# A change to a kernel

A Trainium2 kernel in raw Bass. Each change is traced through the code before it is run; then its result is given, and at the end why.

## The inputs

From the reference program:

~~~python
D_MODEL = 1024
BATCH = 1
SEQ = 256
DEPTH = 1
DEC_BATCH = 8
DEC_SEQ = 8
PAST_LEN = 2048
PAGE_SIZE = 128
SSD_D_INNER = D_MODEL
SSD_HEADDIM = 64
SSD_HEADS = SSD_D_INNER // SSD_HEADDIM
SSD_GROUPS = 2
SSD_STATE = 128
SSD_CONV = 4
SSD_CHUNK = 128
SSD_CONV_DIM = SSD_D_INNER + 2 * SSD_GROUPS * SSD_STATE
S5_WIDTH = D_MODEL
S5_GROUP = 16
S5_GROUPS = S5_WIDTH // S5_GROUP
S5_STATE = 64
IN_PROJ_SPLITS = (
    SSD_D_INNER,
    SSD_D_INNER + SSD_CONV_DIM,
    SSD_D_INNER + SSD_CONV_DIM + SSD_HEADS,
    SSD_D_INNER + SSD_CONV_DIM + SSD_HEADS + S5_WIDTH,
    SSD_D_INNER + SSD_CONV_DIM + SSD_HEADS + S5_WIDTH + D_MODEL,
)
IN_PROJ_DIM = SSD_D_INNER + SSD_CONV_DIM + SSD_HEADS + S5_WIDTH + 2 * D_MODEL
MEM_LEN = 256
MEM_HEADS = 4
MEM_HEAD_DIM = D_MODEL // MEM_HEADS
MOE_GROUPS = 4
MOE_EXPERTS_PER_GROUP = 8
MOE_TOP_K = 2
MOE_D_FF = D_MODEL // 2
NORM_EPS = 1e-6
kernel_name = 'hybrid_ssd_s5_memxattn_hmoe_step'
~~~

The reference program's inputs, by name, type and shape:

~~~text
x_prompt: float32 [1, 256, 1024]
x_sample: float32 [8, 8, 1024]
state_conv: float32 [1, 8, 3, 1536]
state_ssd: float32 [1, 8, 16, 64, 128]
state_s5_re: float32 [1, 8, 64, 64]
state_s5_im: float32 [1, 8, 64, 64]
cache_mem_k: float32 [1, 8, 256, 4, 256]
cache_mem_v: float32 [1, 8, 256, 4, 256]
mem_prompt: float32 [1, 256, 1024]
norm_mix_g: float32 [1, 1024]
w_in: float32 [1, 1024, 5648]
conv_w: float32 [1, 4, 1536]
conv_b: float32 [1, 1536]
ssd_dt_bias: float32 [1, 16]
ssd_a_log: float32 [1, 16]
ssd_d: float32 [1, 16]
ssd_norm_g: float32 [1, 1024]
w_ssd_branch: float32 [1, 1024, 1024]
s5_lambda_re: float32 [1, 64, 64]
s5_lambda_im: float32 [1, 64, 64]
s5_log_step: float32 [1, 64]
s5_b_re: float32 [1, 64, 64, 16]
s5_b_im: float32 [1, 64, 64, 16]
s5_c_re: float32 [1, 64, 16, 64]
s5_c_im: float32 [1, 64, 16, 64]
s5_d: float32 [1, 1024]
w_glu: float32 [1, 1024, 2048]
b_glu: float32 [1, 2048]
w_mix_out: float32 [1, 1024, 1024]
norm_mem_q_g: float32 [1, 1024]
norm_mem_kv_g: float32 [1, 1024]
w_mem_q: float32 [1, 1024, 1024]
w_mem_k: float32 [1, 1024, 1024]
w_mem_v: float32 [1, 1024, 1024]
w_mem_o: float32 [1, 1024, 1024]
norm_ffn_g: float32 [1, 1024]
w_router_group: float32 [1, 1024, 4]
b_router_group: float32 [1, 4]
w_router_expert: float32 [1, 1024, 32]
b_router_expert: float32 [1, 32]
w_exp_gate: float32 [1, 4, 8, 1024, 512]
w_exp_up: float32 [1, 4, 8, 1024, 512]
w_exp_down: float32 [1, 4, 8, 512, 1024]
norm_final_g: float32 [1024]
~~~

## The kernel

This version passes the check below. Parts that the changes do not touch are left out, as marked.

~~~python
from contextlib import ExitStack
import concourse.bass as bass
from concourse import mybir
F32 = mybir.dt.float32
F32R = mybir.dt.float32r
I32 = mybir.dt.int32
ACT = mybir.ActivationFunctionType
ALU = mybir.AluOpType
AX = mybir.AxisListType
P = 128
D = 1024
KT = D // P
NP, NS = 256, 64
T = NP + NS
NB, LS = 8, 8
# ... lines 16 to 28 left out
BLK = 512
CH = 2048
RAW = 16
EX = 4
NQ = NG * NE // EX
ES = P // EX
PHASE = ("U0", "U1", "U2", "U3", "E0", "E1")
UNIT = {}
# ... lines 37 to 41 left out
NU = len(UNIT)
NCH = EX * NU
# ... lines 44 to 61 left out
USE = {e: (SB[n % 4], n // 4) for n, e in enumerate(SIDE)}
# ... lines 63 to 66 left out
Q = LS
NCK = T // Q
PCK = NP // Q
HST = NST // 2
COL = {"z": 0, "xbc": D, "dt": D + CD, "u5": D + CD + HEADS, "ga": D + CD + HEADS + D, "gb": D + CD + HEADS + 2 * D}
V_MIX, V_SSD, V_Q, V_KV, V_FFN, V_D5, V_GLU, V_CW, V_CB = 0, 8, 16, 24, 32, 40, 48, 64, 112
BLOCKS = (
    [(f"u5{i}", "w_in", COL["u5"] + BLK * i) for i in range(2)]
    + [(f"mk{i}", "w_mem_k", BLK * i) for i in range(2)]
    + [(f"mv{i}", "w_mem_v", BLK * i) for i in range(2)]
    + [(f"xbc{i}", "w_in", COL["xbc"] + BLK * i) for i in range(3)]
    + [(f"z{i}", "w_in", COL["z"] + BLK * i) for i in range(2)]
    + [(f"ga{i}", "w_in", COL["ga"] + BLK * i) for i in range(2)]
    + [("gb0", "w_in", COL["gb"])]
    + [(f"sb{i}", "w_ssd_branch", BLK * i) for i in range(2)]
    + [("gb1", "w_in", COL["gb"] + BLK)]
    + [("gv0", "w_glu", 0), ("gg0", "w_glu", D), ("gv1", "w_glu", BLK), ("gg1", "w_glu", D + BLK)]
    + [(f"mx{i}", "w_mix_out", BLK * i) for i in range(2)]
    + [(f"q{i}", "w_mem_q", BLK * i) for i in range(2)]
    + [(f"o{i}", "w_mem_o", BLK * i) for i in range(2)]
# ... lines 87 to 91 left out
for _name, _, _ in BLOCKS[SPLIT0:]:
# ... lines 93 to 101 left out
def plan():
# ... lines 103 to 143 left out
    j += [f"mx3{NC - 1}", "q0", "fq6", "fq7", "q1", "rsb"] + [f"q{m}" for m in range(2, KT)]
# ... lines 145 to 162 left out
PLAN = plan()
RB = 6
BANK = {job: (n % RB, n // RB) for n, job in enumerate(PLAN)}
assert len(BANK) == len(PLAN)
LAST = {f"{kind}{i}": f"{kind}{4 * i + 3}" for kind, n in (("u5", 2), ("xbc", 3), ("mk", 2)) for i in range(n)}
LAST.update({f"mv{i}": f"mv{2 * i + 1}" for i in range(2)})
SEMS = (
    "ld_par ld_x ld_mem ld_small ld_s5 ld_b ld_st0 ld_st1 ld_st2 ld_st3 ld_k0 ld_k1 ld_k2 ld_v0 ld_v1 ld_v2 ld_h ld_fin "
# ... lines 171 to 177 stand in the diff
def layer(nc, a, o):
    ctx = ExitStack()
    with ctx:
        def sb(name, shape, dt=F32):
            return ctx.enter_context(nc.sbuf_tensor(name, shape, dt))
        def sem(name):
            return ctx.enter_context(nc.semaphore(name))
        ring_at = (nc.sbuf_base + 31) // 32 * 32
# ... lines 186 to 212 left out
        ones = sb("ones", [P, P])
        upto = sb("upto", [P, P])
        before = sb("before", [P, P])
# ... lines 216 to 236 left out
        g2 = sb("g2", [P, KT])
# ... lines 238 to 240 left out
        rs1 = sb("rs1", [P, 5])
        rs = sb("rs", [P, 5])
        comb = sb("comb", [P, NC, NE])
        np_i = sb("np_i", [P, 1], I32)
        win = sb("win", [P, 10])
        ranks = sb("ranks", [P, ES])
        psum = [ctx.enter_context(nc.psum_tensor(f"bank{i}", [P, 512], F32)) for i in range(8)]
        s = {n: sem(n) for n in SEMS}
# ... lines 249 to 255 stand in the diff
            b, turn = BANK[job]
            eng.wait_ge(full[b], turn + 1)
        def done(eng, job):
            b, turn = BANK[job]
            eng.wait_ge(free[b], turn + 1)
        def emptied(ins, job):
            ins.then_inc(free[BANK[job][0]], 1)
        def loads(n):
# ... lines 264 to 270 left out
        xt = r(0, NC, D)
# ... lines 272 to 274 left out
        vm = w(7168, 2, D)
        xn = [w(5120, D), w(6144, D)]
        st_nat = w(7168, 2, 2, P)
        cv_nat = w(7680, CD)
        junk = w(11264, D)
# ... lines 280 to 292 left out
        memraw = view(ring[:, 21504:23552], (2, D))
# ... lines 294 to 314 left out
        kout = w(13056, 2, D)
        s5out = w(15104, 6, P)
        ncout = w(16128, CD)
        xdt = r(0, NC, D)
        wx = r(3072, NC, D)
# ... lines 320 to 322 left out
        s0T = r(11264, D)
        hl = r(8192, D)
# ... lines 325 to 339 left out
        mrg = w(15616, KT, T)
# ... lines 341 to 343 left out
        h = w(20736, NC, D)
# ... lines 345 to 348 left out
        hn_hi, hn_lo = op(18176), op(0)
        yb_hi, yb_lo = op(9216), op(13056)
        u5_hi, u5_lo = (view(ops[at][:, :], (Q, KT, NCK)) for at in (13056, 2560))
        mrg_hi, mrg_lo = op(0), op(15616)
        q_hi, q_lo = op(18176), op(13056)
        ao_hi, ao_lo = op(0), op(15360)
        rsb = w(9216, T)
        diag = w(9536, NC, P)
        qT = w(2560, KT, T)
        kv = [view(slots[5], (2, 2, D)), view(ring[:, 8192:12288], (2, 2, D)), w(9216, 2, 2, D)]
# ... lines 359 to 366 left out
        tn = w(0, NC, KT, P)
        tT = w(3072, KT, T)
        xs = [w(3072 + D * i, KT, EX, ES) for i in range(2)]
        sel = [w(8704, NC, EX, ES), w(5120, NC, EX, ES)]
        selw = w(5504, NC, EX, ES)
        lgT = w(6144, T)
# ... lines 373 to 379 left out
        raw = ([work[:, at:at + CH] for at in (9216, 11264)] + [ring[:, at:at + CH] for at in (20480, 22528)]
# ... lines 381 to 388 left out
        fy = [w(1024 * i, D) for i in range(NC)]
        def wblock(name, c0):
            return a[name][0][:, c0:c0 + BLK].rearrange("(k p) n -> p k n", p=P)
# ... lines 392 to 395 left out
        def read_passes(eng, reg):
            eng.wait_ge(s["npass"], 1)
# ... lines 398 to 401 left out
        def _(sp):
# ... lines 403 to 405 left out
            def load_block(n):
                name, weight, c0 = BLOCKS[n]
                m = n - STAT_SLOTS
                if m >= SPLIT0:
                    sp.wait_ge(s["wlo"], 2 * (m - SPLIT0) + 2)
# ... lines 411 to 416 left out
            def small(dst, src, sem_):
                sp.dma_start(dst, src).then_inc(s[sem_], 16)
            def load_memory(b):
                for i, (name, short) in enumerate((("cache_mem_k", "k"), ("cache_mem_v", "v"))):
                    if b >= 3:
                        if i == 0:
                            got(sp, f"kt{b - 3}3")
                        else:
                            sp.wait_ge(s["ob_full"], b - 2)
# ... lines 426 to 445 left out
            small(g2[:, :], a["norm_ffn_g"][0].rearrange("(p k) -> p k", p=P), "ld_small")
# ... lines 447 to 480 left out
            sp.dma_start(gfin[0], g_final[:, 0:BLK].to_broadcast([P, BLK])).then_inc(s["ld_fin"], 16)
            sp.dma_start(gfin[1], g_final[:, BLK:D].to_broadcast([P, BLK])).then_inc(s["ld_fin"], 16)
            for b in range(3, NB):
                load_memory(b)
            sp.sem_inc(s["pass_done"], 1)
            def load_chunk(m):
                kind, i, half = ORDER[m // EX]
                e_ = EX * (i % 2) + m % EX
                if kind == "U":
                    src = a[("w_exp_gate", "w_exp_up")[half // 2]][0, i // 2, e_].rearrange("(p k) f -> p (k f)", p=P)
                else:
# ... lines 492 to 500 stand in the diff
            def left(m):
                if m == 0:
                    sp.wait_ge(s["ob_full"], NB - 2)
                elif m == 2:
                    sp.wait_ge(s["ob_full"], NB - 1)
                elif m == 5:
                    sp.wait_ge(s["ob_full"], NB)
                elif m == 7:
                    sp.wait_ge(s["wlo"], unit_of("o0") + 2)
                elif m == 9:
                    sp.wait_ge(s["wlo"], unit_of("o1") + 2)
# ... lines 512 to 515 left out
            npass = passes(sp)
            with sp.Fori(0, npass) as rr:
                sp.wait_ge(s["pass_done"], rr + 1)
                for m in range(NCH):
                    left(m)
                    if m >= RAW and m % EX == 0:
                        sp.wait_ge(s["unit_done"], rr * NU + ((m - RAW) // EX + 1))
                    load_chunk(m)
                for m in range(EX * LASTU, NCH):
                    load_rest(m)
                read_passes(sp, npass)
# ... lines 527 to 529 left out
        def _(pool):
# ... lines 531 to 538 left out
            for v, c in ((ident, 0.0), (ones, 1.0), (upto, 1.0), (before, 1.0), (half2, 0.0)):
# ... lines 540 to 561 left out
            for k in range(1, 5):
                m = 2 ** k
                new, old = rot[:, :, :, m:2 * m], rot[:, :, :, 0:m]
                er = e[:, 3 + k, 0].unsqueeze(1).unsqueeze(3).to_broadcast([P, 2, NST, m])
                ei = e[:, 3 + k, 1].unsqueeze(1).unsqueeze(3).to_broadcast([P, 2, NST, m])
# ... lines 567 to 570 left out
            q(pool.tensor_copy(rm, s5p[:, 0].unsqueeze(2).to_broadcast([P, NST, PCK])))
# ... lines 572 to 574 left out
            pool.tensor_tensor(wr[:, :, :], wr[:, :, :], vec[:, V_FFN:V_FFN + KT].unsqueeze(2).to_broadcast([P, KT, NG + NG * NE]),
                               ALU.mult).then_inc(s["wrg"], 1)
            done(pool, "s5h")
            done(pool, "hi7")
            l8 = [lpow[:, ri, 0].unsqueeze(1).to_broadcast([P, NB, NST]) for ri in range(2)]
# ... lines 580 to 616 left out
        def _(act):
# ... lines 618 to 622 left out
            def rows(dst, src, sem_):
                act.dma_start(dst, src).then_inc(s[sem_], 16)
# ... lines 625 to 712 left out
            def conv_silu(m):
# ... lines 714 to 716 left out
                src = v[:, 256:344].rearrange("p (b l) -> p b l", b=NB)[:, :, 3:11]
                act.activation(xcT[:, m, NP:T].rearrange("p (b l) -> p b l", b=NB), src, ACT.Silu).then_inc(s["xc"], 1)
# ... lines 719 to 783 left out
            def decay(t):
                for hd in (2 * t, 2 * t + 1):
# ... lines 786 to 789 left out
                    for c in range(NC):
                        cols = slice(P * c, P * c + ROWS[c])
                        ins = act.activation(v[:, cols], bank(job)[:, cols], ACT.Relu, scale=-1.0, bias=csk[:, c, hd:hd + 1])
                    emptied(ins, job)
                for hd in (2 * t, 2 * t + 1):
                    done(act, f"cs{hd}")
                    act.activation(dm[hd % 8], dm[hd % 8], ACT.Exp, scale=-1.0).then_inc(s["csm"], 1)
# ... lines 797 to 801 left out
            def rest_z(m):
                act.wait_ge(s["zf"], m - 2)
                act.activation(zT[:, m], psum[6 + (m - 3) % 2][:, 0:T], ACT.Copy).then_inc(s["ze"], 1)
# ... lines 805 to 815 left out
            def split_unit(u):
                if u < UNITS:
# ... lines 818 to 821 left out
                    act.activation(uhi[u % 2], unit_raw(u), ACT.Copy).then_inc(s["whi"], 1)
# ... lines 823 to 827 left out
            for k in range(KT):
                act.activation(hn_hi[:, k], hnT[:, k], ACT.Copy).then_inc(s["hn_hi"], 1)
# ... lines 830 to 843 left out
            for m in range(KT):
# ... lines 845 to 849 left out
                if m == 6:
                    for k in range(KT):
                        act.wait_ge(s["yn"], k + 1)
                        act.activation(yb_hi[:, k], y[:, k], ACT.Copy).then_inc(s["yb_hi"], 1)
                got(act, f"ga{m}")
                emptied(act.activation(mrg[:, m], bank(f"ga{m}")[:, 0:T], ACT.Tanh, scale=0.5), f"ga{m}")
            def gate_b(m):
                got(act, f"gb{m}")
                emptied(act.activation(thB[m], bank(f"gb{m}")[:, 0:T], ACT.Tanh, scale=0.5), f"gb{m}")
# ... lines 859 to 864 left out
            for m in range(4, KT):
# ... lines 866 to 868 left out
                if m == 4:
                    done(act, "fy7")
                    act.activation(u5_hi, u5T, ACT.Copy).then_inc(s["u5_hi"], 1)
            def merged_hi(m):
                act.wait_ge(s["glu_used"], m + 1)
                act.activation(mrg_hi[:, m], mrg[:, m], ACT.Copy).then_inc(s["mrg_hi"], 1)
            for m in range(KT):
                if m % 4 == 0:
                    if m:
                        act.wait_ge(s["glu_used"], m)
                    for k in range(m, m + 4):
                        if k % 2 == 0:
                            split_unit(unit_of(f"gv{m // 4}") + (k - m) // 2 + 1)
                        got(act, f"gv{k}")
                        emptied(act.activation(by_chunk(val[:, k - m]), bank(f"gv{k}")[:, 0:T].rearrange("p (j c) -> p j c", j=Q), ACT.Identity,
# ... lines 884 to 895 stand in the diff
                done(act, f"{job}{i}{c}")
                act.activation(usq[job][0:R], h[0:R, c, 256 * i:256 * (i + 1)], ACT.Square, accum_out=ssp[0:R, c, i:i + 1]).then_inc(
                    s["ssq"], 1)
                act.wait_ge(s["ssq"], n0 + NC * i + c + 1)
            def rows_hi(k):
                got(act, f"fq{k}")
                act.activation(q_hi[:, k], bank(f"fq{k}")[:, 0:T], ACT.Copy, scale=vec[:, V_Q + k:V_Q + k + 1]).then_inc(
                    s["q_hi"], 1)
# ... lines 904 to 921 left out
            got(act, "rsb")
            emptied(act.activation(rsb, bank("rsb")[:, 0:T], ACT.Copy, scale=1.0 / 16), "rsb")
            def keys(b):
                for i in range(2):
                    got(act, f"kt{b}{2 * i}")
                    if b >= 2 and i == 0:
                        act.wait_ge(s["sb_full"], b - 1)
# ... lines 929 to 934 left out
            def exps(k):
                act.wait_ge(s["nmax"], k + 1)
                emptied(act.activation(pr[k % 2], bank(f"sc{k}")[:, 0:MEM], ACT.Exp, bias=att[:, k % 2, 0:1],
                                       accum_out=att[:, k % 2, 1:2]), f"sc{k}")
            def sample_exps(b):
                act.wait_ge(s["nmax_s"], b + 1)
                act.activation(spr[b % 2], psum[6][:, 0:MEM], ACT.Exp, bias=satt[:, b % 2, 0:1],
                               accum_out=satt[:, b % 2, 1:2]).then_inc(s["pexp_s"], 1)
            def attended(c0, c1):
                act.activation(ao_hi[:, :, c0:c1], aoT[:, :, c0:c1], ACT.Copy).then_inc(s["ao_hi"], 1)
            exps(0)
            sample_exps(0)
            for k in range(NB):
# ... lines 948 to 952 left out
                if k >= 2:
                    act.wait_ge(s["ob_full"], k - 1)
# ... lines 955 to 959 left out
                else:
                    act.wait_ge(s["sb_full"], NB)
# ... lines 962 to 967 left out
            def features(k):
                got(act, f"ft{k}")
                emptied(act.activation(tT[:, k], bank(f"ft{k}")[:, 0:T], ACT.Copy), f"ft{k}")
# ... lines 971 to 984 left out
            act.wait_ge(s["lgT"], 1)
            act.activation(lgT[0:NG + NG * NE], psum[6][0:NG + NG * NE, 0:T], ACT.Copy).then_inc(s["rt_lg"], 1)
            act.wait_ge(s["rsn"], 1)
            for c in range(NC):
                R = ROWS[c]
                act.activation(tn[0:R, c], h[0:R, c].rearrange("p (q k) -> p k q", k=KT), ACT.Copy, scale=rs[0:R, c:c + 1]).then_inc(
                    s["tn"], 1)
            act.wait_ge(s["rt_a"], 1)
            act.activation(rt[:, 2, :, 0:NG], rt[:, 1, :, 0:NG], ACT.Exp).then_inc(s["rt_e"], 1)
            act.wait_ge(s["rt_d"], 1)
            act.activation(rt[:, 12, :, 0:1], rt[:, 11, :, 0:1], ACT.Exp).then_inc(s["rt_x"], 1)
            npass = passes(act)
            with act.Fori(0, npass) as rr:
                def side(item):
                    b, n_ = USE[item]
                    act.wait_ge(s[f"side{b}"], rr * USES[b] + (n_ + 1))
                    return psum[b]
                def taken(ins, item):
                    ins.then_inc(s[f"got{USE[item][0]}"], 1)
                def unit(kind, i, half):
# ... lines 1005 to 1011 stand in the diff
                def gated(i):
                    unit("U", i, 1)
                    if i:
                        act.wait_ge(s["hid"], rr * NQ + i)
                    act.activation(gs, psum[0][:, :], ACT.Silu).then_inc(s["sil"], 1)
                def turned(i):
                    b = side(f"T{i}")
                    taken(act.activation(hhT.rearrange("p j x n -> p (j x n)"), b[:, :], ACT.Copy), f"T{i}")
                def weights_in(i):
                    b = side(f"W{i}")
                    if i >= 2:
                        side(f"S{i - 2}.{2 * NC - 1}")
                    taken(act.activation(wT[i % 2], b[:, 0:T], ACT.Copy), f"W{i}")
                def outputs(i):
                    act.wait_ge(s["half_done"], rr * NQ + (i + 1))
                    if i:
                        side(f"S{i - 1}.{2 * NC - 1}")
                    act.activation(ysb[:, 0:BLK], psum[2][:, :], ACT.Copy).then_inc(s["y_a"], 1)
                act.wait_ge(s["pass_done"], rr + 1)
# ... lines 1031 to 1041 left out
                read_passes(act, npass)
                act.activation(tab[:, :], ones[:, 0:1], ACT.Sqrt)
                for c in range(NC):
                    R = ROWS[c]
                    b, n_ = USE[f"S{NQ - 1}.{2 * c + 1}"]
                    act.wait_ge(s[f"got{b}"], rr * USES[b] + (n_ + 1))
                    act.activation(hsq[0:R], h[0:R, c], ACT.Square, accum_out=ss[0:R, c:c + 1]).then_inc(s["ss_fin"], 1)
                    act.wait_ge(s["ss_fin"], rr * NC + (c + 1))
                act.wait_ge(s["var"], rr + 5)
# ... lines 1051 to 1054 left out
        def _(pe):
            at = [0]
            def take(job):
# ... lines 1058 to 1062 left out
                return psum[b]
# ... lines 1064 to 1070 left out
            def proj(kind, m, src, N):
# ... lines 1072 to 1076 left out
                for k in range(KT):
                    ins = nc.tensor.matmul(b[:, 0:N], wv[:, k, P * (m % 4):P * (m % 4 + 1)], src[:, k, 0:N],
                                           start=(k == 0), stop=(k == KT - 1))
                end(ins, job)
            def proj_tok(job, block_, src, c, R):
                b = take(job)
                wv = blk(block_)
                for k in range(KT):
                    ins = nc.tensor.matmul(b[0:R, :], src[:, k, P * c:P * c + R], wv[:, k, :],
# ... lines 1086 to 1372 left out
            def proj_split(kind, m, hi_, lo_, ready=None):
                job, u = f"{kind}{m}", unit_of(f"{kind}{m // 4}", m % 4 // 2)
                b = take(job)
                pe.wait_ge(s["wlo"], u + 1)
# ... lines 1377 to 1384 left out
            def tok_part(kind, i, c, hi_, lo_, b, k0, k1):
                R, u = ROWS[c], unit_of(f"{kind}0") + i
                pe.wait_ge(s["wlo"], u + 1)
# ... lines 1388 to 1406 left out
            pe.wait_ge(s["yb_lo"], KT)
# ... lines 1408 to 1411 left out
            pe.wait_ge(s["u5_lo"], 1)
# ... lines 1413 to 1422 left out
            pe.wait_ge(s["mrg_lo"], KT - 1)
# ... lines 1424 to 1426 left out
            pe.wait_ge(s["mrg_lo"], KT)
# ... lines 1428 to 1439 left out
            def queries(m, b, k0, k1):
                u = unit_of("q0", 0)
                pe.wait_ge(s["wlo"], u + 1)
                for k in range(k0, k1):
                    pe.wait_ge(s["q_lo"], k + 1)
# ... lines 1445 to 1458 left out
            pe.wait_ge(s["diag"], 1)
# ... lines 1460 to 1483 left out
            def sample_scores(bb):
                for i in range(4):
                    done(pe, f"kt{bb}{i}")
                if bb:
                    pe.wait_ge(s["pexp_s"], bb)
                cols = slice(NP + LS * bb, NP + LS * (bb + 1))
                for hd in range(MH):
                    for k in range(2):
                        ins = nc.tensor.matmul(psum[6][32 * hd:32 * hd + LS, 0:MEM], qT[:, 2 * hd + k, cols],
                                               kbT[bb % 2][:, 2 * hd + k], start=(k == 0), stop=(k == 1))
                ins.then_inc(s["sb_full"], 1)
            def sample_out(bb):
                b = take(f"ot{bb}")
                pe.wait_ge(s["osb"], bb + 1)
# ... lines 1498 to 1502 left out
            pe.wait_ge(s["zeroed"], 1)
            sample_scores(0)
            for k in range(NB):
# ... lines 1506 to 1509 left out
                pe.wait_ge(s["prn"], k + 1)
# ... lines 1511 to 1516 left out
                pe.wait_ge(s["pexp_s"], k + 1)
# ... lines 1518 to 1532 left out
                if k:
                    pe.wait_ge(s["osb"], k)
                for h_ in range(MH):
                    for i in range(2):
                        ins = nc.tensor.matmul(psum[7][32 * h_:32 * h_ + LS, 0:MD], spT[k % 2][:, i, 32 * h_:32 * h_ + LS],
                                               V[:, i, MD * h_:MD * (h_ + 1)], start=(i == 0), stop=(i == 1))
                ins.then_inc(s["ob_full"], 1)
# ... lines 1540 to 1548 left out
            def logits(k):
                done(pe, f"ft{k}")
                if k == 0:
                    pe.wait_ge(s["osb"], NB)
                ins = nc.tensor.matmul(psum[6][0:NG + NG * NE, 0:T], wr[:, k], tT[:, k], start=(k == 0), stop=(k == KT - 1))
                if k == KT - 1:
                    ins.then_inc(s["lgT"], 1)
            pe.wait_ge(s["wrg"], 1)
            for i in range(4):
                for c in range(NC):
                    if i == 0:
                        pe.wait_ge(s["ao_lo"], c + 1)
# ... lines 1561 to 1565 left out
                    tok_split("o", i, c, ao_hi, ao_lo)
# ... lines 1567 to 1573 left out
            logits(5)
            features(6)
            features(7)
            logits(6)
            logits(7)
            b = take("lg")
            pe.wait_ge(s["rt_lg"], 1)
            for c in range(NC):
                R = ROWS[c]
# ... lines 1583 to 1588 stand in the diff
            for c in range(NC - 1):
                ins = nc.tensor.matmul(b[:, nx * (c + 1):NC * nx], ones[:, :],
                                       moh[:, c:c + 1, NG:].to_broadcast([P, NC - 1 - c, nx]), start=False, stop=(c == NC - 2))
            end(ins, "rk")
            for c in range(NC):
                R = ROWS[c]
                ins = nc.tensor.matmul(psum[7][:, 0:nx], ones[0:R, :], moh[0:R, c, NG:], start=(c == 0), stop=(c == NC - 1))
            ins.then_inc(s["nm"], 1)
            assert at[0] == len(PLAN)
# ... lines 1598 to 1600 left out
            npass = passes(pe)
            with pe.Fori(0, npass) as rr:
                def side(item):
                    b, n_ = USE[item]
                    if n_:
                        pe.wait_ge(s[f"got{b}"], rr * USES[b] + n_)
                    return psum[b]
                def full_(ins, item):
                    ins.then_inc(s[f"side{USE[item][0]}"], 1)
                def evacuated(*items):
                    need = {}
                    for b, n_ in [USE[r] for r in items]:
                        need[b] = max(need.get(b, 0), n_ + 1)
# ... lines 1614 to 1626 stand in the diff
                    for k in range(4):
                        kk = 4 * half + k
                        for x in range(EX):
                            ins = nc.tensor.matmul(psum[part][ES * x:ES * (x + 1), :], xs[i % 2][:, kk, x], wt[x][:, k],
                                                   start=(kk == 0), stop=(kk == KT - 1))
                    ins.then_inc(s["unit_done"], 1)
                def down(i, half):
                    if half == 0:
                        evacuated(f"T{i}")
                        if i:
                            pe.wait_ge(s["y_a"], rr * NQ + i)
                            pe.wait_ge(s["y_b"], rr * NQ + i)
                    wd = [v.rearrange("p (k n) -> p k n", k=2) for v in loaded(UNIT["E", i, half])]
                    for k in range(2):
                        j = 2 * half + k
                        if k and UNIT["E", i, half] == LASTU:
                            pe.wait_ge(s["raw_rest"], (rr + 1) * (16 * EX))
                        for n_ in range(2):
                            for x in range(EX):
                                ins = nc.tensor.matmul(psum[2 + n_][ES * x:ES * (x + 1), :], hhT[:, j, x],
                                                       wd[x][:, k, BLK * n_:BLK * (n_ + 1)], start=(j == 0), stop=(j == 3))
# ... lines 1648 to 1659 stand in the diff
                                                   sel[i % 2][0:R, c].rearrange("p x n -> p (x n)"), start=(c == 0),
                                                   stop=(c == NC - 1))
                    full_(ins, f"X{i}.{r_}")
                def weights_in(i):
                    b = side(f"W{i}")
                    pe.wait_ge(s["selw"], rr * NQ + (i + 1))
                    for c in range(NC):
                        R = ROWS[c]
                        ins = tr(b[:, P * c:P * c + R], selw[0:R, c].rearrange("p x n -> p (x n)"), R)
                    full_(ins, f"W{i}")
                def turn(i):
                    b = side(f"T{i}")
                    pe.wait_ge(s["hid"], rr * NQ + (i + 1))
# ... lines 1673 to 1675 left out
                def scatter(i, k):
                    b = side(f"S{i}.{k}")
                    c, half = divmod(k, 2)
                    if k == 0:
                        evacuated(f"W{i}")
                    pe.wait_ge(s["y_b" if half else "y_a"], rr * NQ + (i + 1))
                    full_(nc.tensor.matmul(b[0:ROWS[c], :], wT[i % 2][:, P * c:P * c + ROWS[c]],
                                           ysb[:, BLK * half:BLK * (half + 1)], start=True, stop=True), f"S{i}.{k}")
                def side_work(item):
                    kind, (a_, *b_) = item[0], [int(v) for v in item[1:].split(".")]
                    {"X": experts_in, "W": weights_in, "T": turn, "S": scatter}[kind](a_, *b_)
# ... lines 1687 to 1692 stand in the diff
                            gate_up(i, int(c[1]))
                        elif c[0] == "E" and i:
                            down(i - 1, int(c[1]))
                        if i == 0 and c == "U0":
                            pe.wait_ge(s["npass"], 1)
                        for item in EXTRA[i].get(c, ()):
                            side_work(item)
                read_passes(pe, npass)
# ... lines 1701 to 1703 left out
        def _(dve):
# ... lines 1705 to 1710 left out
            def root(use, cols=slice(0, NC)):
                TS(var[:, cols], ss[:, cols], 1.0 / D, EPS, ALU.mult, ALU.add).then_inc(s["var"], 1)
# ... lines 1713 to 1727 left out
            dve.tensor_copy(lamrow[0:NST, 2].rearrange("p (h n) -> p h n", h=2), lsrow[0:NST].unsqueeze(2).to_broadcast([NST, 2, 64]))
            dve.tensor_copy(ddrow[0:KT].rearrange("p (h n) -> p h n", h=2),
                            dd8[0:KT].unsqueeze(2).to_broadcast([KT, 2, 64])).then_inc(s["rows"], 1)
# ... lines 1731 to 1737 left out
            def scaled(i, src, R):
                TS(xn[i % 2][0:R], src, rs[0:R, i:i + 1], None, ALU.mult).then_inc(s["xn"], 1)
            def turned(kind, c, R, dst, v0):
                for hf in range(2):
                    job = f"{kind}{c}{hf}"
                    got(dve, job)
                    emptied(TT(dst[:, 4 * hf:4 * hf + 4, P * c:P * c + R],
                               bank(job)[:, :].rearrange("p (k l) -> p k l", k=4)[:, :, 0:R],
                               vec[:, v0 + 4 * hf:v0 + 4 * hf + 4].unsqueeze(2).to_broadcast([P, 4, R]), ALU.mult), job)
# ... lines 1747 to 1795 left out
            root(1, slice(NC, NC + 2))
# ... lines 1797 to 1945 left out
            for c in range(NC):
                R = ROWS[c]
                for i in range(2):
                    job = f"tr{c}{i}"
                    got(dve, job)
                    src = bank(job)[0:R, :].rearrange("p (n d) -> p n d", n=8)
                    cols, hs = slice(512 * i, 512 * i + 512), slice(8 * i, 8 * i + 8)
                    TT(xdt[0:R, c, cols].rearrange("p (n d) -> p n d", n=8), src,
                       dt_[0:R, c, hs].unsqueeze(2).to_broadcast([R, 8, HD]), ALU.mult)
                    emptied(TT(wx[0:R, c, cols].rearrange("p (n d) -> p n d", n=8), src,
                               wend[0:R, c, hs].unsqueeze(2).to_broadcast([R, 8, HD]), ALU.mult), job)
                job = f"cb{c}"
                got(dve, job)
                emptied(TT(cbT[0:R, :, P * c:P * c + R], bank(job)[0:R, 0:2 * P].rearrange("p (g l) -> p g l", g=2)[:, :, 0:R],
                           (upto[:, :], upto[:, :], upto_s[:, :, :].rearrange("p b l -> p (b l)"))[c].unsqueeze(1).to_broadcast(
                               [R, 2, R]), ALU.mult), job)
            done(dve, "tb2")
            for g in range(2):
                ins = TT(bblk[0:NS, g], btok[0:NS, 2, g].unsqueeze(1).to_broadcast([NS, NB, P]),
# ... lines 1965 to 2000 left out
            for g in range(2):
                cols = slice(512 * g, 512 * g + 512)
                q(TT(hl[:, cols].rearrange("p (n d) -> p n d", n=8), s0T[:, cols].rearrange("p (n d) -> p n d", n=8),
                     etot[:, 1, 8 * g:8 * g + 8].unsqueeze(2).to_broadcast([P, 8, HD]), ALU.mult))
                got(dve, f"s1{g}")
                emptied(TT(hl[:, cols], hl[:, cols], bank(f"s1{g}")[:, :], ALU.add), f"s1{g}")
            def split_unit(u):
                if u < UNITS:
                    dve.wait_ge(s["whi"], u + 1)
                    TT(ulo[u % 2], unit_raw(u), uhi[u % 2].bitcast(F32), ALU.subtract).then_inc(s["wlo"], 1)
            def low(part, high, whole, v, count):
                dve.wait_ge(s[part + "_hi"], count)
                TT(v(high[1]), v(whole), v(high[0]).bitcast(F32), ALU.subtract).then_inc(s[part + "_lo"], 1)
            split_unit(0)
            dve.wait_ge(s["zf"], 5)
            for k in range(KT):
                low("hn", (hn_hi, hn_lo), hnT, lambda x: x[:, k], k + 1)
# ... lines 2018 to 2024 left out
            emptied(TS(yv, bank("ssy")[:, 0:T], 1.0 / D, EPS, ALU.mult, ALU.add), "ssy")
# ... lines 2026 to 2035 left out
            for m in range(KT):
                low("yb", (yb_hi, yb_lo), y, lambda x: x[:, m], m + 1)
            split_unit(5)
            split_unit(6)
            for m in range(KT):
# ... lines 2041 to 2044 left out
                emptied(STT(out=mrg[:, m], in0=mrg[:, m], scalar=1.0, in1=bank(f"sb{m}")[:, 0:T], op0=ALU.add, op1=ALU.mult),
                        f"sb{m}")
            done(dve, "sb7")
            split_unit(unit_of("gb1", 1))
            low("u5", (u5_hi, u5_lo), u5T, lambda x: x, 1)
            split_unit(unit_of("gv0", 0))
            for m in range(KT):
                if m % 4 == 0:
                    for i in range(2):
# ... lines 2054 to 2066 stand in the diff
                dve.wait_ge(s["q_hi"], k + 1)
                got(dve, f"fq{k}")
                ins = STT(out=q_lo[:, k], in0=bank(f"fq{k}")[:, 0:T], scalar=vec[:, V_Q + k:V_Q + k + 1],
                          in1=q_hi[:, k].bitcast(F32), op0=ALU.mult, op1=ALU.subtract)
                ins.then_inc(s["q_lo"], 1)
                dve.wait_ge(s["q_lo"], k + 1)
                dve.sem_inc(free[BANK[f"fq{k}"][0]], 1)
            def added(i, c):
                R, job = ROWS[c], f"mx{i}{c}"
# ... lines 2076 to 2088 left out
            dve.wait_ge(s["ssq"], 4 * NC)
            q(dve.tensor_reduce(ss[:, 0:NC], ssp[:, :, :], AX.X, ALU.add))
            TS(var[:, 0:NC], ss[:, 0:NC], 1.0 / D, EPS, ALU.mult, ALU.add).then_inc(s["var"], 1)
# ... lines 2092 to 2095 left out
            newton(slice(0, NC))
            for c in range(NC):
                ins = TS(diag[:, c], ident[:, :], rs[:, c:c + 1], None, ALU.mult)
            ins.then_inc(s["diag"], 1)
            dve.memset(psum[6][:, :], 0.0)
            dve.memset(psum[7][:, :], 0.0).then_inc(s["zeroed"], 1)
            def keys(b):
                for i in range(2):
                    job = f"kt{b}{2 * i + 1}"
                    got(dve, job)
                    if b >= 2 and i == 0:
                        dve.wait_ge(s["sb_full"], b - 1)
# ... lines 2108 to 2110 left out
            done(dve, "rsb")
            for m in range(KT):
# ... lines 2113 to 2115 left out
                emptied(TT(qT[:, m], bank(f"q{m}")[:, 0:T], rsb, ALU.mult), f"q{m}")
            split_unit(unit_of("o0", 1))
            def minus_max(v, src, name):
                q(dve.reduce_max(v[:, 3:4], src[:, 0:MEM], AX.X))
                TS(v[:, 0:1], v[:, 3:4], -1.0, None, ALU.mult).then_inc(s[name], 1)
            def normalized(k):
# ... lines 2122 to 2124 left out
                TS(pr[k % 2], pr[k % 2], v[:, 2:3], None, ALU.mult).then_inc(s["prn"], 1)
# ... lines 2126 to 2135 left out
            def sample_max(b):
                dve.wait_ge(s["sb_full"], b + 1)
                minus_max(satt[:, b % 2], psum[6], "nmax_s")
            got(dve, "sc0")
            minus_max(att[:, 0], bank("sc0"), "nmax")
            keys(0)
            sample_max(0)
            for k in range(NB):
                normalized(k)
                if k < NB - 1:
                    got(dve, f"sc{k + 1}")
                    minus_max(att[:, (k + 1) % 2], bank(f"sc{k + 1}"), "nmax")
# ... lines 2148 to 2153 left out
                dve.wait_ge(s["pexp_s"], k + 1)
                q(dve.reciprocal(v[:, 2:3], v[:, 1:2]))
                dve.wait_ge(s["ob_full"], k + 1)
                TS(oS, psum[7][:, 0:MD], v[:, 2:3], None, ALU.mult).then_inc(s["osb"], 1)
                if k < NB - 1:
                    sample_max(k + 1)
                else:
                    low("ao", (ao_hi, ao_lo), aoT, lambda x: x[:, :, 0:P], 1)
                    low("ao", (ao_hi, ao_lo), aoT, lambda x: x[:, :, P:NP], 2)
            sample_out(NB - 1)
            low("ao", (ao_hi, ao_lo), aoT, lambda x: x[:, :, NP:T], 3)
            def features(k):
                got(dve, f"ft{k}")
                emptied(dve.tensor_copy(tT[:, k], bank(f"ft{k}")[:, 0:T]), f"ft{k}")
# ... lines 2168 to 2180 left out
            dve.wait_ge(s["ssq"], 8 * NC)
            q(dve.tensor_reduce(ss[:, 0:NC], ssp[:, :, :], AX.X, ALU.add))
            TS(var[:, 0:NC], ss[:, 0:NC], 1.0 / D, EPS, ALU.mult, ALU.add).then_inc(s["var"], 1)
# ... lines 2184 to 2186 left out
            newton(slice(0, NC), "rsn")
# ... lines 2188 to 2200 left out
            def first_max(step, src, k, mx, out):
                step(dve.tensor_reduce(top(mx), src, AX.X, ALU.max))
                step(TT(rt[:, 3, :, 0:k], src, wide(top(mx), k), ALU.is_equal))
                step(STT(out=rt[:, 5, :, 0:k], in0=rt[:, 3, :, 0:k], scalar=-99.0,
                         in1=iota[:, 0:k].unsqueeze(1).to_broadcast([P, NC, k]), op0=ALU.mult, op1=ALU.add))
                step(dve.tensor_reduce(top(6), rt[:, 5, :, 0:k], AX.X, ALU.min))
# ... lines 2207 to 2210 left out
            TT(rt[:, 1, :, 0:NG], lgG, wide(top(0), NG), ALU.subtract).then_inc(s["rt_a"], 1)
            rte = rt[:, 24:28].rearrange("p i c n -> p (i c n)").rearrange("p (c g e) -> p c g e", c=NC, g=NG)
            q(TT(rte, lgE.rearrange("p c (g e) -> p c g e", g=NG), oh.unsqueeze(3).to_broadcast([P, NC, NG, NE]), ALU.mult))
            q(dve.tensor_reduce(rt[:, 8], rte.rearrange("p c g e -> p c e g"), AX.X, ALU.add))
# ... lines 2215 to 2218 left out
            TT(om, oh.unsqueeze(3).to_broadcast([P, NC, NG, NE]), rt[:, 22].unsqueeze(2).to_broadcast([P, NC, NG, NE]),
               ALU.mult).then_inc(s["rt_m"], 1)
            TT(top(11), top(14), top(9), ALU.subtract).then_inc(s["rt_d"], 1)
            dve.wait_ge(s["rt_m"], 1)
# ... lines 2223 to 2226 left out
            def chosen(i):
                return TT(sel[i % 2], ranks[:, :].unsqueeze(1).unsqueeze(1).to_broadcast([P, NC, EX, ES]),
                          plc[:, :, EX * i:EX * (i + 1)].unsqueeze(3).to_broadcast([P, NC, EX, ES]), ALU.is_equal)
            chosen(0).then_inc(s["sel"], 1)
            dve.wait_ge(s["rt_e"], 1)
            q(dve.tensor_reduce(top(7), rt[:, 2, :, 0:NG], AX.X, ALU.add))
            dve.wait_ge(s["rt_x"], 1)
# ... lines 2234 to 2238 left out
            dve.wait_ge(s["nm"], 1)
            q(dve.reduce_max(rt[:, 20, 0, 0:1], psum[7][:, 0:NG * NE], AX.X))
            q(TT(win[:, 0:9], win[:, 0:9], rt[:, 20, 0, 0:1].to_broadcast([P, 9]), ALU.is_lt))
            q(dve.tensor_reduce(rt[:, 21, 0, 0:1], win[:, 0:9], AX.X, ALU.add))
            TS(np_i[:, :], rt[:, 21, 0, 0:1], 1.0, None, ALU.add).then_inc(s["npass"], 1)
            npass = passes(dve)
            with dve.Fori(0, npass) as rr:
                def side(item):
                    b, n_ = USE[item]
                    dve.wait_ge(s[f"side{b}"], rr * USES[b] + (n_ + 1))
                    return psum[b]
                def taken(ins, item):
                    ins.then_inc(s[f"got{USE[item][0]}"], 1)
                def unit(kind, i, half):
                    dve.wait_ge(s["unit_done"], rr * NU + (UNIT[kind, i, half] + 1))
                def select(i):
                    if i >= 2:
                        side(f"X{i - 2}.1")
                    chosen(i).then_inc(s["sel"], 1)
                def weigh(i):
                    k = EX * (i % 2)
                    if i:
                        side(f"W{i - 1}")
                    dve.wait_ge(s["sel"], rr * NQ + (i + 1))
                    TT(selw, sel[i % 2], comb[:, :, k:k + EX].unsqueeze(3).to_broadcast([P, NC, EX, ES]), ALU.mult).then_inc(
                        s["selw"], 1)
                def next_window():
                    TS(ranks[:, :], ranks[:, :], float(ES), None, ALU.add).then_inc(s["window"], 1)
                    dve.wait_ge(s["window"], rr + 1)
                    chosen(0).then_inc(s["sel"], 1)
                def experts_in(i):
                    b = side(f"X{i}.1")
                    taken(TT(xs[i % 2][:, 4:8].rearrange("p k x n -> p k (x n)"), b[:, :].rearrange("p (k n) -> p k n", k=4),
                             g2[:, 4:8].unsqueeze(2).to_broadcast([P, 4, P]), ALU.mult), f"X{i}.1")
                def hidden(i):
                    dve.wait_ge(s["sil"], rr * NQ + (i + 1))
                    unit("U", i, 3)
                    if i:
                        side(f"T{i - 1}")
                    TT(hh, psum[1][:, :].rearrange("p (n j) -> p j n", j=4), gs.rearrange("p (n j) -> p j n", j=4),
                       ALU.mult).then_inc(s["hid"], 1)
                def outputs(i):
                    unit("E", i, 1)
                    if i:
                        side(f"S{i - 1}.{2 * NC - 1}")
                    dve.tensor_copy(ysb[:, BLK:D], psum[3][:, :]).then_inc(s["y_b"], 1)
                def scatter(i, k):
                    b = side(f"S{i}.{k}")
                    c, half = divmod(k, 2)
                    R = ROWS[c]
                    v = h[0:R, c, BLK * half:BLK * (half + 1)]
                    taken(TT(v, v, b[0:R, :], ALU.add), f"S{i}.{k}")
# ... lines 2291 to 2296 stand in the diff
                        if i + 1 < NQ:
                            experts_in(i + 1)
                        hidden(i)
                    else:
                        next_window()
                    if i:
                        outputs(i - 1)
                        if i < NQ:
                            for k in range(2 * NC):
# ... lines 2306 to 2310 left out
                read_passes(dve, npass)
                for k in range(2 * NC):
                    scatter(NQ - 1, k)
                for b in SB:
                    dve.wait_ge(s[f"got{b}"], (rr + 1) * USES[b])
                dve.sem_inc(s["pass_done"], 1)
                dve.wait_ge(s["ss_fin"], rr * NC + NC)
                TS(var[:, 0:NC], ss[:, 0:NC], 1.0 / D, EPS, ALU.mult, ALU.add).then_inc(s["var"], 1)
                dve.wait_ge(s["rs0"], rr + 5)
            newton(slice(0, NC))
            dve.wait_ge(s["ld_fin"], 32)
            for c in range(NC):
                R = ROWS[c]
                for i in range(2):
                    v = slice(BLK * i, BLK * (i + 1))
# ... lines 2326 to 2336 left out
_OUTS = [
    ("yp", (1, NP, D)), ("ys", (NB, LS, D)), ("cvp", (1, 1, 3, CD)), ("ssdp", (1, 1, HEADS, HD, STATE)),
# ... lines 2339 to 2341 left out
def kernel(**inputs):
# ... lines 2343 to 2356 left out
    return tuple(r.results[0][f"out_{name}_dram"] for name, _ in _OUTS)
~~~

## The check

Each version is built for the chip and then run in the instruction-level simulator with its race detector on. The run must end, and the outputs must be finite and agree with the reference within bounds. A version can fail by a data race, a semaphore race, a deadlock, NaN or inf, wrong values, a read of memory that it has not written, or a refusal by the build. The simulator fills memory that was never written with NaN and refuses most reads of bytes that still belong to an earlier tile. The race detector takes semaphore waits and drains, with what follows from them, as order. Queue order serves between TensorE's matmuls and transposes, except in the row-tile case below; on another engine it does not order a compute instruction's write after an earlier compute instruction's read, whatever the distance. It also counts as data races, when nothing orders them, two engines on one PSUM bank and 32-partition quadrant, reads included; two matmuls from different row tiles of one tiling mode into one bank and quadrant; and two Pool instructions in which different Q7 cores both read or both write the same 16 partitions, the cores being counted from each operand's start partition. A wait on an engine's compute instruction covers its earlier compute instructions. Most reads of SBUF or PSUM bytes last written under another tensor's name are refused, padding included.

## Change 1, to the kernel above

~~~diff
--- before.py
+++ after.py
@@ -171,7 +171,7 @@
     "dve act pool consts rows ss var rs0 xn s5w s5c s5par bmat btab rtab rot hprev sls ctab kbd xc convout "
     "u5_out u5_in "
     "zs dtx sp_e dt_ready cs_in wdec etot bblk zf ze csm mt y_done ysq yr yn glu_used "
-    "whi wlo hn_hi hn_lo yb_hi yb_lo u5_hi u5_lo mrg_hi mrg_lo q_hi q_lo ao_hi ao_lo diag rsb ssq rsn tn wrg nmax prn nmax_s pexp_s sb_full ob_full osb zeroed lgT rt_lg nm rt_a rt_e rt_m rt_d rt_x window npass "
+    "whi wlo hn_hi hn_lo yb_hi yb_lo u5_hi u5_lo mrg_hi mrg_lo q_hi q_lo ao_hi ao_lo diag rsb ssq rsn tn wrg nmax prn nmax_s pexp_s sb_full ob_full osb zeroed lgT rt_lg nm xs0 rt_a rt_e rt_m rt_d rt_x window npass "
     "raw_rest unit_done half_done sil hid sel selw side4 side5 side6 side7 got4 got5 got6 got7 y_a y_b pass_done fy "
         "out_kv out_s5 out_st0 out_st1 out_st2 out_st3 out_hl ss_fin out_y out_y0"
 ).split()
@@ -249,7 +249,7 @@
         full = [sem(f"full{i}") for i in range(RB)]
         free = [sem(f"free{i}") for i in range(RB)]
         w_in_sem = [sem(f"w_slot{i}") for i in range(STAT_SLOTS)]
-        raw_in = [sem(f"raw_in{i}") for i in range(RAW)]
+        raw_in = [sem(f"raw_in{i}") for i in range(RAW // EX)]
         def bank(job):
             return psum[BANK[job][0]]
         def got(eng, job):
@@ -492,9 +492,9 @@
                     src = a["w_exp_down"][0, i // 2, e_].rearrange("(p k) f -> p (k f)", p=P)
                 src = src[:, CH * (half % 2):CH * (half % 2 + 1)]
                 if m // EX == LASTU:
-                    sp.dma_start(raw[m % RAW][:, 0:D], src[:, 0:D]).then_inc(raw_in[m % RAW], 16)
+                    sp.dma_start(raw[m % RAW][:, 0:D], src[:, 0:D]).then_inc(raw_in[m // EX % (RAW // EX)], 16)
                 else:
-                    sp.dma_start(raw[m % RAW], src).then_inc(raw_in[m % RAW], 16)
+                    sp.dma_start(raw[m % RAW], src).then_inc(raw_in[m // EX % (RAW // EX)], 16)
             def load_rest(m):
                 src = a["w_exp_down"][0, NG - 1, EX + m % EX].rearrange("(p k) f -> p (k f)", p=P)
                 sp.dma_start(raw[m % RAW][:, D:CH], src[:, CH + D:2 * CH]).then_inc(s["raw_rest"], 16)
@@ -884,12 +884,12 @@
                                                bias=vec[:, V_GLU + k:V_GLU + k + 1]), f"gv{k}")
                 if m % 2 == 0:
                     split_unit(unit_of(f"gg{m // 4}") + m % 4 // 2 + 1)
+                if m:
+                    merged_hi(m - 1)
                 got(act, f"gg{m}")
                 if m >= 2:
                     act.wait_ge(s["glu_used"], m - 1)
                 emptied(act.activation(by_chunk(th[m % 2]), bank(f"gg{m}")[:, 0:T].rearrange("p (j c) -> p j c", j=Q), ACT.Tanh, scale=0.5, bias=hglu[:, m:m + 1]), f"gg{m}")
-                if m:
-                    merged_hi(m - 1)
             merged_hi(KT - 1)
             def unit_squares(job, n0, i, c):
                 R = ROWS[c]
@@ -1005,7 +1005,7 @@
                     act.wait_ge(s["unit_done"], rr * NU + (UNIT[kind, i, half] + 1))
                 def experts_in(i):
                     b = side(f"X{i}.0")
-                    for k in range(4):
+                    for k in range(4 if i else 2):
                         ins = act.activation(xs[i % 2][:, k].rearrange("p x n -> p (x n)"), b[:, P * k:P * (k + 1)], ACT.Copy,
                                              scale=g2[:, k:k + 1])
                     taken(ins, f"X{i}.0")
@@ -1583,6 +1583,10 @@
                 ins = tr(b[0:R, 64 * c:64 * c + NG + NG * NE], lgT[0:NG + NG * NE, P * c:P * c + R], NG + NG * NE)
             end(ins, "lg")
             b = take("rk")
+            def busy(n=1):
+                for _ in range(n):
+                    nc.tensor.matmul(psum[7][:, :], ones[:, :], tT[:, 0:2].rearrange("p k t -> p (k t)")[:, 0:BLK], start=True, stop=True)
+            busy(6)
             pe.wait_ge(s["rt_m"], 1)
             nx = NG * NE
             nc.tensor.matmul(b[:, 0:NC * nx], before[:, :], moh[:, :, NG:], start=True, stop=False)
@@ -1614,13 +1618,15 @@
                     for b, k in need.items():
                         pe.wait_ge(s[f"got{b}"], rr * USES[b] + k)
                 def loaded(u):
-                    for m in range(EX * u, EX * u + EX):
-                        pe.wait_ge(raw_in[m % RAW], (rr * (NCH // RAW) + (m // RAW + 1)) * 16)
+                    n_ = RAW // EX
+                    pe.wait_ge(raw_in[u % n_], (rr * (NU // n_) + (u // n_ + 1)) * (16 * EX))
                     return [raw[m % RAW] for m in range(EX * u, EX * u + EX)]
                 def gate_up(i, j):
                     part, half = divmod(j, 2)
                     if j < 2:
                         evacuated(f"X{i}.{j}")
+                        if i == 0 and j == 0:
+                            pe.wait_ge(s["xs0"], rr + 1)
                     if half == 0 and i:
                         pe.wait_ge(s[("sil", "hid")[part]], rr * NQ + i)
                     wt = [v.rearrange("p (k n) -> p k n", k=4) for v in loaded(UNIT["U", i, j])]
@@ -1648,12 +1654,16 @@
                             if j == 3 and n_ == 0:
                                 ins.then_inc(s["half_done"], 1)
                     ins.then_inc(s["unit_done"], 1)
+                def filler():
+                    nc.tensor.matmul(psum[6][:, :], ones[:, :], tn[:, 0].rearrange("p k t -> p (k t)")[:, 0:BLK], start=True, stop=True)
                 def experts_in(i, r_):
                     b = side(f"X{i}.{r_}")
                     if r_ == 0:
                         pe.wait_ge(s["sel"], rr * NQ + (i + 1))
                         pe.wait_ge(s["tn"], NC)
                     for j in range(4):
+                        if i == 0 and r_ == 0 and j == 2:
+                            filler()
                         for c in range(NC):
                             R = ROWS[c]
                             ins = nc.tensor.matmul(b[:, P * j:P * (j + 1)], tn[0:R, c, 4 * r_ + j],
@@ -1687,6 +1697,7 @@
                 pe.wait_ge(s["pass_done"], rr + 1)
                 for item in LEAD:
                     side_work(item)
+                filler()
                 for i in range(NQ + 1):
                     for c in PHASE:
                         if c[0] == "U" and i < NQ:
@@ -2054,13 +2065,13 @@
                         split_unit(unit_of(f"gv{m // 4}") + i + 1)
                 if m % 2 == 0:
                     split_unit(unit_of(f"gg{m // 4}") + m % 4 // 2 + 1)
+                if m:
+                    low("mrg", (mrg_hi, mrg_lo), mrg, lambda x: x[:, m - 1], m)
                 v = val[:, m % 4]
                 done(dve, f"gg{m}")
                 q(STT(out=v, in0=th[m % 2], scalar=1.0, in1=v, op0=ALU.add, op1=ALU.mult))
                 q(STT(out=v, in0=thB[m], scalar=1.0, in1=v, op0=ALU.add, op1=ALU.mult))
                 STT(out=mrg[:, m], in0=v, scalar=0.5, in1=mrg[:, m], op0=ALU.mult, op1=ALU.add).then_inc(s["glu_used"], 1)
-                if m:
-                    low("mrg", (mrg_hi, mrg_lo), mrg, lambda x: x[:, m - 1], m)
             low("mrg", (mrg_hi, mrg_lo), mrg, lambda x: x[:, KT - 1], KT)
             dve.wait_ge(s["ld_h"], 32)
             def rows_lo(k):
@@ -2291,6 +2302,9 @@
                 dve.wait_ge(s["pass_done"], rr + 1)
                 weigh(0)
                 select(1)
+                b = side("X0.0")
+                TT(xs[0][:, 2:4].rearrange("p k x n -> p k (x n)"), b[:, 2 * P:4 * P].rearrange("p (k n) -> p k n", k=2),
+                   g2[:, 2:4].unsqueeze(2).to_broadcast([P, 2, P]), ALU.mult).then_inc(s["xs0"], 1)
                 experts_in(0)
                 for i in range(NQ + 1):
                     if i < NQ:
~~~

### Trace

1. The hunks, in order.
- a. New semaphore `xs0`.
- b. `raw_in` shrinks from RAW = 16 semaphores to RAW // EX = 4.
- c. `load_chunk`: chunk m increments `raw_in[m // EX % 4]`; the buffer is still `raw[m % RAW]`.
- d. ScalarE: `merged_hi(m - 1)` moves ahead of `got(act, gg{m})`; `glu_used`, `mrg_hi`.
- e. ScalarE `experts_in(0)` copies k = 0, 1 only from the bank of "X0.0".
- f. TensorE: `busy(6)`, six matmuls into all of `psum[7]`, reading `ones` and `tT[:, 0:2]`.
- g. `loaded(u)`: one wait per unit.
- h. `gate_up(0, 0)` waits `xs0 >= rr + 1`.
- i. `filler()` writes all of `psum[6]`, reads `tn[:, 0]`; called inside X0.0 at j == 2.
- j. `filler()` again after the LEAD items.
- k. VectorE: `low("mrg", m - 1)` moves ahead of `done(dve, gg{m})`.
- l. VectorE reads the bank of "X0.0", columns 256:512, writes `xs[0][:, 2:4]`, increments `xs0`.

2. Hunks b, c, g. Can a wait on a shared semaphore be met before all four chunks have landed? Unit u is chunks 4u..4u+3, all on `raw_in[u % 4]`, 64 per unit. PHASE has 4 U and 2 E items and NQ = 32/4 = 8, so NU = 48 and NCH = 192; the old code's NCH // RAW = 12 agrees with NU // 4 = 12. The waits for rr = 0: u = 0 waits `raw_in[0] >= 64`, u = 3 waits `raw_in[3] >= 64`, u = 4 waits `raw_in[0] >= 128`, u = 47 waits `raw_in[3] >= 768`. For rr = 1, u = 0 waits 832 = 13·64. Each value is the full total of the DMAs issued so far on that semaphore, provided unit u + 4 is not yet in flight. The line `sp.wait_ge(s["unit_done"], rr * NU + ((m - RAW) // EX + 1))` at m = 16 waits for unit 0, whose matmuls follow TensorE's wait in `loaded(0)`. Across passes `sp.wait_ge(s["pass_done"], rr + 1)` holds the first four units. The Trainium skill, "DMA: Bandwidth & Descriptors", warns that a later DMA's increments can fill an earlier one's count; here the only awaited value is the sum of all four, so no partial count is used. The LASTU unit still posts four increments of 16. These two waits close the question.

3. Hunks d, k. Is there a new cycle? ScalarE at trip m: `merged_hi(m - 1)` waits `glu_used >= m`, then does the Tanh of gg{m}. VectorE at trip m: `low` waits `mrg_hi >= m`, then `done(gg{m})`, then raises `glu_used` to m + 1. For m = 1: `glu_used` = 1 comes from VectorE trip 0, which needs only gg0; ScalarE raises `mrg_hi` to 1; VectorE passes `low`; ScalarE empties gg1. For m = 4, ScalarE waits `glu_used >= 4` already at the head of the trip. For m = 7 the same chain uses 7. The `split_unit` calls precede the moved lines on both engines, so TensorE's `wlo` for gg{m} is not held behind them. `low` reads `mrg[:, m - 1]`, written by VectorE's own STT, and the order runs through `glu_used` to ScalarE and back by `mrg_hi`. The chain only moves forward, so no deadlock arises here.

4. Hunk f, operands. `tT[:, 0:2]` flattened has 640 columns, of which 512 are taken; the output is one bank of 512 fp32. `tT[:, 0]` and `tT[:, 1]` are ordered by `done(pe, f"ft{k}")` in `logits`. The last earlier reader of `psum[7]` is `TS(oS, psum[7]...)`, covered by `pe.wait_ge(s["osb"], NB)` in `logits(0)`. The following "nm" group begins with `start=(c == 0)` on all 128 partitions and overwrites columns 0:32, in TensorE queue order. Before the passes, VectorE reads only `psum[7][:, 0:NG * NE]` after `nm`. The `osb` wait is what orders this write.

5. Hunks i, j, the read. `filler` reads `tn[:, 0]` on 128 partitions, after `pe.wait_ge(s["tn"], NC)`. T = 320 gives chunks of 128, 128, 64 rows, so chunk 0 is written in full by `act.activation(tn[0:R, c], ...)`. The first call comes after that wait in X0.0; the second comes after LEAD, which VectorE's prologue (`weigh(0)`, `select(1)`, `experts_in(0)`) suggests holds X0.0. No unwritten bytes are read.

6. Hunks i, j, the write. `psum[6]` is a side bank (`side6`, `got6`). If a LEAD item lands in bank 6, the second `filler` overwrites it and races with its reader; if X0.0 itself were in bank 6, the first would too. SB, SIDE and LEAD stand in lines left out, so this cannot be settled from the printed code. In pass 0 the last reader of bank 6 is ScalarE's `lgT` copy, covered by `pe.wait_ge(s["rt_lg"], 1)`. This place stays open.

7. Hunks e, l. Do two engines now read one bank at once? ScalarE: `b = side("X0.0")` waits `side{b} >= rr * USES[b] + (n_ + 1)`, then two activations read columns 0:128 and 128:256 on partitions 0–127. VectorE: `b = side("X0.0")` waits on the same semaphore for the same value, then `TT` reads columns 256:512 of the same bank on partitions 0–127. Both are released by TensorE's single `full_(ins, "X0.0")`.

8. Is anything ordering the two reads? Before the new `TT`, VectorE waits `pass_done >= 1`, `sel >= 1` in `weigh(0)` (its own increment), and nothing in `select(1)`, since i < 2. `taken(ins, "X0.0")` increments `got{b}`, but VectorE has no wait on it at this point; its `got` waits come at the end of the pass. In the other direction, `xs0` is awaited only in TensorE's `gate_up(0, 0)`. ScalarE's printed loop head waits `pass_done` and the side semaphore. Its call sequence is left out, but the only later VectorE signals are `got` of "X0.1", `hid` and `y_b`, and no printed ScalarE helper ahead of `gated(0)` waits on them. `gated(0)` needs `unit_done`, which needs `evacuated("X0.0")`, so ScalarE's copy comes earlier than it.

9. The consequence. The Trainium skill, "PSUM — Partial Sum Buffer", states that two engines on one bank and quadrant collide, ScalarE read against VectorE read included, even at disjoint columns. The check counts this as a data race. All four quadrants of the bank are shared, in pass rr = 0, which always runs.

10. Remaining points on hunk l. The write side is sound: `xs[0][:, 0:2]` and `xs[0][:, 2:4]` are disjoint, and TensorE waits on both `got` and `xs0` before reading. The bank's next TensorE writer waits `got{b}`, which covers only ScalarE; VectorE's read is covered once `gate_up(0, 0)` has passed `xs0`. The `TT` has one PSUM input, which is legal. `xs0` rises once per pass and matches `rr + 1`.

11. Weighing. The build should accept the kernel, steps 2 to 5 close, and step 6 is open; if it is a fault, it is a bank race as well. The finding of steps 7 to 9 is unordered on every schedule and is met at the start of the first expert pass, after everything in steps 3 and 4 has run. The forecast is a data race: ScalarE and VectorE reading the bank of "X0.0" with no semaphore between them.

Verdict before the run: it fails with a data race (chance of passing: 4 in 100).

### Result

The version failed with a data race.

~~~text
PsumBankConflict: PSUM bank conflict (core 0): Activation READ(bank4) and the earlier DVE READ(bank4) both use PSUM bank 4, partitions 0-31, and nothing orders them: the earlier instruction is DVE instruction #685 and engine Activation is only synchronized with DVE instructions through #672.
Prior Instruction I-8930 : DVE TensorTensor wait:S[side4]>=R[DVE_tmp_8927] out=[dt.float32@work_set+3328:[[23820, 128], [1, 256]]] in=[dt.float32@bank4_set+256:[[512, 128], [1, 256]], dt.float32@g2_set+2:[[8, 128], [1, 2], [0, 128]]] op=AluOpType.mult  update:S[xs0]++1
Current Instruction I-1680 : ACT Activation wait:S[side4]>=R[Activation_tmp_1677] out=[dt.float32@work_set+3072:[[23820, 128], [1, 128]]] in=[dt.float32@bank4_set:[[512, 128], [1, 128]], 0, dt.float32@g2_set:[[8, 128], [1, 1]], 0] func=ActivationFunctionType.Copy 
~~~

## Trying a fix

Steps 7 to 9 found this fault. Instruction I-8930 is VectorE's new `TT` on columns 256:512 of "X0.0", and I-1680 is ScalarE's copy of columns 0:128. Both wait only on `side4`, and both read bank 4, partitions 0-31.

~~~diff
--- before.py
+++ after.py
@@ -1006,4 +1006,6 @@
                 def experts_in(i):
                     b = side(f"X{i}.0")
+                    if i == 0:
+                        act.wait_ge(s["xs0"], rr + 1)
                     for k in range(4 if i else 2):
                         ins = act.activation(xs[i % 2][:, k].rearrange("p x n -> p (x n)"), b[:, P * k:P * (k + 1)], ACT.Copy,
~~~

ScalarE now reads the bank of "X0.0" only after VectorE's `TT` has raised `xs0` to rr + 1, so its `got4` increment also covers VectorE's read for the bank's next writer. VectorE reaches the `TT` through `pass_done`, `sel` and `side4`, none of which needs ScalarE's copy, so no cycle arises. The remaining risk is a hidden fault, chiefly `filler` in `psum[6]` if the left-out LEAD list uses that bank; that seems unlikely. Chance of passing: 88 in 100.

The patched version passed the check.

The run confirms that the added wait removes the conflict without a deadlock or a hidden second fault; the patched version was not run on a chip. It cures the fault: order between the two reads is what was missing. It gives up the overlap of the two engines' halves of "X0.0". TensorE's own `xs0` wait in `gate_up` is now redundant, since `got4` follows `xs0`. The forecast's "seems unlikely" was a guess at the left-out LEAD.

## Why change 1 failed

The deciding rule is in the Trainium skill, "PSUM — Partial Sum Buffer": two engines on one bank and 32-partition quadrant collide, read against read and at disjoint columns alike. That page reports error status 1004 and mostly wrong data for colliding readers, so on a chip the kernel's results would be at risk whenever the reads overlap (not run on a chip). Before the change each X item had one reader, so within an item no order between ScalarE and VectorE was needed.

The trace in hindsight. The forecast of a data race was right, decided by steps 7 to 9. Step 8 has one false list: "the only later VectorE signals are `got` of "X0.1", `hid` and `y_b`". VectorE also raises `sel`, `selw`, `window`, `pass_done`, `var` and the `got` of other items. The conclusion stands. Step 8 rested on ScalarE's left-out call sequence, and step 5 on a guess about LEAD. Step 6 stayed open on left-out SB, SIDE and LEAD; the message puts "X0.0" in bank 4, not 6. Its clause "the first would too" is false as to a race: the first `filler` is issued before the `full_` of "X0.0", so the readers would wait for it and find columns 0:256 overwritten, which is wrong values and not a race. The patched version keeps both `filler()` calls, `busy(6)` and the four shared `raw_in` semaphores, so the check finds no fault there.

To carry over. When a change splits the evacuation of one PSUM bank between ScalarE and VectorE, check that semaphores, directly or through another engine, order the two reads; the same holds for any two engines on one bank and quadrant, reads or writes. A shared wait on the producer orders neither, and disjoint columns in the same quadrant do not help. A wait of the second reader on the first one's signal removes the conflict, at the price of their overlap; so does giving each engine its own bank, or its own quadrants of one bank.
